# A change to a kernel

A Trainium2 kernel in Tile. Each change is traced through the code before it is run; then its result is given, and at the end why.

## The inputs

From the reference program:

~~~python
D_MODEL = 1024
BATCH = 1
SEQ = 256
DEPTH = 2
GRID_W = 64
CTX_LEN = 256
D_MIX = D_MODEL
N_HEADS_MLA = 8
QK_NOPE_DIM = 64
QK_ROPE_DIM = 32
QK_HEAD_DIM = QK_NOPE_DIM + QK_ROPE_DIM
V_HEAD_DIM = 64
Q_LORA_RANK = 384
KV_LORA_RANK = 256
D_ATTN = N_HEADS_MLA * V_HEAD_DIM
D_CONV = D_MIX // 4
CONV_WIDTH = 31
D_POOL = D_MIX // 4
POOL_WINDOWS = (2, 4, 8, 16)
POOL_GROUP_DIM = D_POOL // len(POOL_WINDOWS)
ROPE_THETA = 10000.0
Q_BLOCK = 128
OFF_Q = 0
OFF_KV = OFF_Q + Q_LORA_RANK
OFF_KR = OFF_KV + KV_LORA_RANK
OFF_CONV = OFF_KR + QK_ROPE_DIM
OFF_POOL = OFF_CONV + 2 * D_CONV
D_IN = OFF_POOL + D_POOL
N_GROUPS = 4
EXPERTS_PER_GROUP = 8
N_EXPERTS = N_GROUPS * EXPERTS_PER_GROUP
TOP_K_IN_GROUP = 2
D_EXPERT = D_MODEL // 4
LN_EPS = 1e-5
RMS_EPS = 1e-6
DEEPNORM_ALPHA = (2 * DEPTH) ** 0.25
DEEPNORM_BETA = (8 * DEPTH) ** -0.25
kernel_name = "hymba_mla_conformer_pool_hmoe_diffusion_trunk"
~~~

The reference program's inputs, by name, type and shape:

~~~text
x: float32 [1, 256, 1024]
c: float32 [1, 1024]
ctx: float32 [1, 256, 1024]
c_ctx: float32 [1024]
w_ada: float32 [2, 1024, 6144]
b_ada: float32 [2, 6144]
w_in: float32 [2, 1024, 1440]
g_q: float32 [2, 384]
w_uq: float32 [2, 384, 768]
g_kv: float32 [2, 256]
w_ukv: float32 [2, 256, 1024]
conv_w: float32 [2, 31, 256]
conv_b: float32 [2, 256]
conv_ln_g: float32 [2, 256]
conv_ln_b: float32 [2, 256]
pool_w: float32 [2, 4, 64, 64]
pool_scale: float32 [2, 256]
w_out: float32 [2, 1024, 1024]
ln1_g: float32 [2, 1024]
ln1_b: float32 [2, 1024]
w_router_group: float32 [2, 1024, 4]
b_router_group: float32 [2, 4]
w_router_expert: float32 [2, 1024, 32]
b_router_expert: float32 [2, 32]
w_gate: float32 [2, 32, 1024, 256]
w_up: float32 [2, 32, 1024, 256]
w_down: float32 [2, 32, 256, 1024]
ln2_g: float32 [2, 1024]
ln2_b: float32 [2, 1024]
~~~

## The kernel

This version passes the check below. Parts that the changes do not touch are left out, as marked.

~~~python
import math
from contextlib import ExitStack
import concourse.bass as bass
import concourse.tile as tile
from concourse import mybir
from concourse.bass import ds
from concourse._compat import with_exitstack
FT = mybir.dt.float32
FR = mybir.dt.float32r
BF = mybir.dt.bfloat16
I32 = mybir.dt.int32
AF = mybir.ActivationFunctionType
OP = mybir.AluOpType
AX = mybir.AxisListType
D = 1024
L = 2
E = 32
NG, EG = 4, 8
H = 8
DE = 256
LN_EPS, RMS_EPS = 1e-5, 1e-6
ALPHA = (2 * L) ** 0.25
QSCALE = 1.0 / math.sqrt(96.0)
CAP = 64
RING = 6
FILL = ((0, 1, 1, 1, 1, 3), (4, 0, 0, 0))
PA = (0, 1)
VP = (5, 7, 9)
SPG = ((2, 4, 6, 10, 12, 14, 16, 18, 20), (2, 4, 6, 10, 12, 14, 16, 20))
SHARE = (0, 1)
@with_exitstack
def trunk(ctx: ExitStack, tc: tile.TileContext, a, out, dbg=None, cap=CAP):
    nc = tc.nc
    V, S, G, T = nc.vector, nc.scalar, nc.gpsimd, nc.tensor
    MP = bass.MemoryType.PSUM
    def dump(name, ap):
        if dbg is not None and name in dbg:
            nc.gpsimd.dma_start(dbg[name], ap)
    per = ctx.enter_context(tc.tile_pool(name="per", bufs=1))
    dr = ctx.enter_context(tc.tile_pool(name="dr", bufs=1, space=bass.MemoryType.DRAM))
    plan = []
    def ada_src(l, sec):
        w = a["w_ada"][l, :, sec * D:(sec + 1) * D].rearrange("(p j) c -> p j c", j=8)
        for jp in range(4):
            plan.append((("ada", l, sec, jp), w[:, 2 * jp:2 * jp + 2, :], (2, D)))
    def in_src(l):
        w = a["w_in"][l].rearrange("(p j) c -> p j c", j=8)
        for n, c0 in (("a", 672), ("g", 928), ("p", 1184)):
            plan.append(((n, l), w[:, :, c0:c0 + 256], (8, 256)))
    def inq_src(l):
        w = a["w_in"][l].rearrange("(p j) c -> p j c", j=8)
        for h in range(2):
            plan.append((("q", l, h), w[:, 4 * h:4 * h + 4, 0:384], (4, 384)))
    def ink_src(l):
        w = a["w_in"][l].rearrange("(p j) c -> p j c", j=8)
        for h in range(2):
            plan.append((("k", l, h), w[:, 4 * h:4 * h + 4, 384:672], (4, 288)))
    def uq_src(l):
        w = a["uq"][l].rearrange("(p j) c -> p j c", j=3)
        for h in range(2):
            plan.append((("uq", l, h), w[:, :, 512 * h:512 * h + 512], (3, 512)))
    def ukv_src(l):
        plan.append((("ukv", l), a["w_ukv"][l].rearrange("(p j) c -> p j c", j=2), (2, 1024)))
    def out_src(l):
        w = a["w_out"][l].rearrange("(b p) c -> p b c", p=128)
        for hf in range(2):
            for bb in (1, 0):
                plan.append((("out", l, hf, bb), w[:, 4 * bb:4 * bb + 4, 512 * hf:512 * hf + 512], (4, 512)))
    def expert(nm, l, pick):
        if nm == "wd":
            return [pick(a["w_down"][l]).rearrange("o (p j) c -> p (o j) c", j=2)]
        h = int(nm[1])
        return [pick(a[w][l]).rearrange("o (p j) c -> p (o j) c", j=8)[:, 4 * h:4 * h + 4, :]
                for w in ("w_gate", "w_up")]
    def exp_src(l):
        def piece(nm, key, pick):
            plan.append(((nm,) + key, lambda: expert(nm, l, pick), (2, 1024)))
        def pair(nm, i):
            for e in (2 * i, 2 * i + 1):
                piece(nm, (l, e), lambda w, e=e: w[e:e + 1])
        def picked(nm):
            piece(nm, ("v",), lambda w: w[ds(extra[0], 1)])
# ... lines 83 to 102 left out
        for key in ((0, 3), (0, 4), (0, 5)) if l == 0 else ((1, 4),):
# ... lines 104 to 111 left out
    issued, done_n, live = [0], [0], {}
    free, retired, extra = [], [], []
    def slot(t):
        free.append(t)
        pump()
    def pump():
        while issued[0] < len(plan) and free:
# ... lines 119 to 133 left out
            issued[0] += 1
    def get(key):
        return live[key][0]
    def done(key):
        assert plan[done_n[0]][0] == key, (key, plan[done_n[0]][0])
        t = live.pop(key)[1]
        done_n[0] += 1
        if not any(t is r for r in retired):
            free.append(t)
        pump()
    cpk = per.tile([128, 17], FT, name="cpk")
# ... lines 145 to 147 left out
    x = per.tile([128, 4, D], FT, name="x")
    cr = per.tile([128, 2178], FT, name="cr")
    cst = cr[:, 0:1154]
    rw = cr[:, 1154:2178].rearrange("p (k c) -> p k c", k=4)
    def first_loads():
        for t in range(4):
            nc.sync.dma_start(x[:, t, :], a["x" if t < 2 else "ctx"][0, 128 * (t % 2):128 * (t % 2) + 128, :])
    for k in range(RING):
        slot(per.tile([128, 2048], FT, name=f"ring{k}"))
# ... lines 157 to 160 left out
    def small(l):
        nc.scalar.dma_start(rw, a["rpack"][l])
        pk = per.tile([128, 655], FT, tag="ppack", name="ppack")
        nc.scalar.dma_start(pk, a["ppack"][l])
        P = {"gq": pk[:, 0:3], "gkv": pk[:, 3:5], "prm": pk[:, 5:75].rearrange("p (b k) -> p b k", b=2),
             "plw": pk[:, 75:331].rearrange("p (b c) -> p b c", b=2),
             "wr": pk[:, 331:619].rearrange("p (j c) -> p j c", j=8), "brb": pk[:, 619:655], "rows": rw}
        return P
    iot = per.tile([128, 512], FT, name="iot")
    G.iota(iot, pattern=[[1, 512]], base=1, channel_multiplier=0, allow_small_or_imprecise_dtypes=True)
    tokid = per.tile([128, 4], FT, name="tokid")
    G.iota(tokid, pattern=[[128, 4]], base=1, channel_multiplier=1, allow_small_or_imprecise_dtypes=True)
    ident = per.tile([128, 128], FT, name="ident")
    V.tensor_scalar(ident, iot[:, :128], tokid[:, 0:1], None, op0=OP.is_equal)
    upper = per.tile([128, 128], BF, name="upper")
    V.tensor_scalar(upper, iot[:, :128], tokid[:, 0:1], None, op0=OP.is_gt)
    ones = per.tile([128, 128], BF, name="ones")
    V.memset(ones, 1.0)
    scw = per.tile([128, 8, 38], FT, name="scw")
    V.memset(scw, 0.0)
    sg = per.tile([128, 2, 8], FT, name="sg")
# ... lines 182 to 185 left out
    d4 = per.tile([128, 4], FT, name="d4")
    G.iota(d4, pattern=[[-1, 4]], base=4, channel_multiplier=0, allow_small_or_imprecise_dtypes=True)
    d8 = per.tile([128, 8], FT, name="d8")
    G.iota(d8, pattern=[[-1, 8]], base=8, channel_multiplier=0, allow_small_or_imprecise_dtypes=True)
    caps = per.tile([128, 7], FT, name="caps")
    G.iota(caps, pattern=[[cap, 7]], base=cap, channel_multiplier=0, allow_small_or_imprecise_dtypes=True)
    nhalf = per.tile([128, 8], FT, name="nhalf")
    V.memset(nhalf, -0.5)
    def rsqrt(dst, src, n):
        G.tensor_tensor(dst, src, nhalf[:, :n], op=OP.pow)
    def big(tag, shape, dt, name):
        return per.tile(shape, dt, tag=tag, name=name)
    def blocks(tag, n, m, dt, name):
        na = (2048 if tag[0] == "c" else 3072) // m
        out_ = []
        for part, k in (("a", min(n, na)), ("b", n - na)):
            if k > 0:
                t = big(tag + part, [128, k, m], dt, name + part)
                out_ += [t[:, i, :] for i in range(k)]
        return out_
    PLACE = {1: (0, 0), 4: (0, 1), 2: (0, 2), 5: (0, 3), 0: (1, 0), 3: (1, 1)}
# ... lines 207 to 209 left out
    def ada_mm(l, sec, ps, j0, j1):
        k = PLACE[sec][1]
        for jq in range(j0, j1):
            w = get(("ada", l, sec, jq))
            for jj in range(2):
                j = 2 * jq + jj
                for q in range(4):
                    T.matmul(ps[32 * q:32 * q + 32, :256], scw[:, j, 6 - 2 * k:38 - 2 * k],
                             w[:, jj, q * 256:q * 256 + 256], start=(j == 0), stop=(j == 7),
                             skip_group_check=True, tile_position=(0, 32 * q))
            done(("ada", l, sec, jq))
    def ada_add(l, sec, ps):
        kind = PLACE[sec][0]
        if (l, kind) not in raw:
            raw[l, kind] = per.tile([128, 256], FT, name=f"raw{l}{kind}")
            V.tensor_copy(raw[l, kind], ps[:, :256])
        else:
            V.tensor_tensor(raw[l, kind], raw[l, kind], ps[:, :256], op=OP.add)
    def ada(l, sec, psum):
        ps = psum()
        ada_mm(l, sec, ps, 0, 4)
        ada_add(l, sec, ps)
    def ada_scales(l, rows, e):
        A = per.tile([128, 256], FT, tag="Arow", name="Arow", bufs=1)
        e.tensor_tensor(A, raw[l, 0], rows[:, 0, :], op=OP.add)
        e.tensor_scalar(A, A, onecol, None, op0=OP.add)
        e.tensor_tensor(A, A, rows[:, 2, :], op=OP.mult)
        return A
    def ada_rows(l, rows):
        A = per.tile([128, 256], FT, tag="Arow", name="Arow", bufs=1)
        B = per.tile([128, 256], FT, tag="Brow", name="Brow", bufs=1)
        V.scalar_tensor_tensor(A, raw[l, 0], onecol, rows[:, 0, :], op0=OP.add, op1=OP.add)
        V.tensor_tensor(B, A, rows[:, 3, :], op=OP.mult)
        V.tensor_tensor(B, B, raw[l, 1], op=OP.add)
        V.tensor_tensor(B, B, rows[:, 1, :], op=OP.add)
        V.tensor_tensor(A, A, rows[:, 2, :], op=OP.mult)
        return A, B
    def ada_channels(A, B):
        out_ = []
        for src in (A, B):
            t = per.tile([128, 8, 32], FT, tag="chan", name="chan", bufs=2)
            V.transpose(t, src.rearrange("p (pl j) -> p j pl", j=8))
            out_.append(t)
        return out_
    def row_to_all(dst, src, r, q0, nq):
        v = src.rearrange("(q r) c -> r q c", r=32)[r:r + 1, q0:q0 + nq]
        nc.sync.dma_start(dst.rearrange("p (q c) -> p q c", q=nq), v.to_broadcast([128, nq, 256]))
    def stats_chain(st, mv, rstd, nmr):
        V.bn_aggr(mv, st)
        V.tensor_scalar(rstd, mv[:, 1:2], LN_EPS, None, op0=OP.add)
        rsqrt(rstd, rstd, 1)
        V.scalar_tensor_tensor(nmr, mv[:, 0:1], -1.0, rstd, op0=OP.mult, op1=OP.mult)
    def mixing(l, P, norm):
        nq = 4 if l == 0 else 2
        NQ = 128 * nq
        ns = nq // 2
        with ExitStack() as cs:
            sb = cs.enter_context(tc.tile_pool(name=f"A{l}", bufs=1, reuse_waits="tile"))
            pp = cs.enter_context(tc.tile_pool(name=f"PA{l}", bufs=8, space=MP, reuse_waits="tile"))
            def psum():
                return pp.tile([128, 512], FT, tag="p", name="p")
            def t2(dt, n=512):
                return sb.tile([128, n], dt, tag="t2", name="t2", bufs=11)
            def wtile(dt):
                return sb.tile([128, 1024], dt, tag="w", name="w", bufs=4)
            lo_n = [0]
            def wsplit(src, n, eng=None):
                hv, lv = (wtile(FR)[:, :n].rearrange("p (a b) -> p a b", a=src.shape[1]) for _ in range(2))
                h_, l_ = (v if len(src.shape) == 3 else v.rearrange("p a (b c) -> p a b c", b=src.shape[2])
                          for v in (hv, lv))
                S.activation(h_, src, AF.Copy)
                lo_n[0] += 1
                (eng or (G if lo_n[0] in SPG[l] else V)).tensor_tensor(l_, src, h_.bitcast(FT), op=OP.subtract)
                return hv, lv
            def mm3(ps, lh, ll, rh, rl, start, stop):
                T.matmul(ps, lh, rh, start=start, stop=False, skip_group_check=True)
                T.matmul(ps, lh, rl, start=False, stop=False, skip_group_check=True)
                T.matmul(ps, ll, rh, start=False, stop=stop, skip_group_check=True)
# ... lines 288 to 302 left out
            hw = per.tile([128, 2, 33], FT, name="hw", tag="hw")
            V.tensor_scalar(hw[:, :, 0:31], prm[:, :, 0:31], 0.5, None, op0=OP.mult)
            V.tensor_scalar(hw[:, :, 31:33], prm[:, :, 32:34], 0.5, None, op0=OP.mult)
            A_, B_ = ada_rows(l, rows)
# ... lines 307 to 335 left out
            def proj_block(src, c):
                wh, wl = wsplit(src[:, :, c * 128:(c + 1) * 128], 1024)
                ps = psum()
                for j in range(8):
                    T.matmul(ps[:, :NQ], wh[:, j, :], hTh[j][:, :NQ], start=(j == 0), stop=False)
                    T.matmul(ps[:, :NQ], wh[:, j, :], hTl[j][:, :NQ], start=False, stop=False)
                    T.matmul(ps[:, :NQ], wl[:, j, :], hTh[j][:, :NQ], start=False, stop=(j == 7))
                return ps
# ... lines 344 to 361 left out
            def conv_taps(b, k0, k1):
                acc = accs[b][:, :NQ].rearrange("p (s c) -> p s c", c=256)
                for k in range(k0, k1):
                    uk = us[b][:, k:k + 542].rearrange("p (s c) -> p s c", c=271)[:, :ns, :256]
                    if k == 0:
                        V.tensor_scalar(acc, uk, hw[:, b, 0:1], prm[:, b, 31:32], op0=OP.mult, op1=OP.add)
                    else:
                        V.scalar_tensor_tensor(acc, uk, hw[:, b, k:k + 1], acc, op0=OP.mult, op1=OP.add)
            pus = [pu_[:, b, :544] for b in range(2)]
            W = 544 if l == 0 else 272
# ... lines 372 to 422 left out
            def rms_T(pss, width, nj, g, dst=None):
                nb = len(pss)
                ss = sb.tile([128, 4], FT, tag="ss", name="ss", bufs=2)
# ... lines 426 to 450 left out
            kr = sb.tile([128, 4, 32], FT, tag="kr", name="kr")
# ... lines 452 to 478 left out
            kt2 = sb.tile([128, 4, 512], FT, tag="kt2", name="kt2")
            KT = [cv1[1][:, 512 * k:512 + 512 * k] for k in range(4)] + [kt2[:, k, :] for k in range(4)]
            QT = [cv0[k][:, o + NQ * e:o + NQ * e + NQ] for k, o in ((1, 0), (0, 1024), (0, 0), (1, 1024))
# ... lines 482 to 495 left out
            def k_pair(hp):
                ps = psum()
                cols = slice(128 * hp, 128 * hp + 128)
                for j in range(2):
                    for n, (x1, x2) in enumerate(((wkh, kT[j][0]), (wkh, kT[j][1]), (wkl, kT[j][0]))):
                        T.matmul(ps, x1[:, j, cols], x2, start=(j == 0 and n == 0), stop=(j == 1 and n == 2))
                S.activation(KT[2 * hp][0:64, :], ps[0:64, :], AF.Copy)
                V.tensor_copy(KT[2 * hp + 1][64:128, :], ps[64:128, :])
            def q_pair(hp):
# ... lines 505 to 516 left out
                if hp % 2:
                    done(("uq", l, hp // 2))
            for hp in range(4):
                k_pair(hp)
# ... lines 521 to 528 left out
            cst = sb.tile([128, 4, 6], FT, tag="cst", name="cst")
            cmv = sb.tile([128, 4, 2], FT, tag="cmv", name="cmv")
            crs = sb.tile([128, 4], FT, tag="crs", name="crs")
            cps = []
            for t in range(nq):
# ... lines 534 to 537 left out
                V.bn_aggr(cmv[:, t, :], cst[:, t, :])
                cps.append(ps)
            V.tensor_scalar(crs[:, :nq], cmv[:, :nq, 1], LN_EPS, None, op0=OP.add)
            rsqrt(crs[:, :nq], crs[:, :nq], nq)
            cns = []
            for t in range(nq):
                n = t2(FT)
                V.tensor_scalar(n[:, :256], cps[t][:, :256], cmv[:, t, 0:1], crs[:, t:t + 1],
                                op0=OP.subtract, op1=OP.mult)
                cns.append(n)
            for b in range(2):
                ps = psum()
# ... lines 550 to 561 left out
            PS, PN, PT = {}, {}, {}
            sm = sb.tile([128, 8, 3, 4], FT, tag="sm", name="sm")
            def scores(h):
# ... lines 565 to 567 left out
                for t in range(2):
                    ps = psum()
                    T.matmul(ps, QT[h][:, t * 128:(t + 1) * 128], KT[h], start=True, stop=True)
                    PS[h].append(ps)
                if nq == 4:
                    ps = psum()
                    for t in range(2):
                        T.matmul(ps[:, t * 256:(t + 1) * 256], QT[h][:, 256 + t * 128:384 + t * 128],
                                 KT[h][:, 256:512], start=True, stop=True, skip_group_check=True)
                    PS[h].append(ps)
                for t in range(2):
                    V.tensor_reduce(sm[:, h, 0, t:t + 1], PS[h][t], op=OP.max, axis=AX.X)
# ... lines 580 to 596 left out
            def p_T(h):
                PT[h] = []
                for c in range(2):
# ... lines 600 to 607 left out
                    else:
                        V.tensor_copy(o, ps)
                    PT[h].append(o)
                if nq == 4:
                    ps = psum()
# ... lines 613 to 617 left out
                    S.activation(o, ps, AF.Copy)
                    PT[h].append(o)
            def pv(h):
                ps = psum()
# ... lines 622 to 638 left out
            def out_part(hf, bi):
                if bi == 0:
                    ops[hf] = [psum() for _ in range(nq)]
                bb = 1 - bi
                w = get(("out", l, hf, bb))
                parts = [wsplit(w[:, 2 * b2:2 * b2 + 2, :], 1024, V) for b2 in range(2)]
                order = [(b2, t) for b2 in range(2) for t in range(nq)]
                if hf == 1 and bi == 1:
                    order = [(b2, t) for t in range(nq) for b2 in range(2)]
                for b2, t in order:
                    wh, wl = parts[b2]
                    for k in range(2):
                        b = 4 * bb + 2 * b2 + k
                        mm3(ops[hf][t], mixh[b][:, t * 128:(t + 1) * 128], mixl[b][:, t * 128:(t + 1) * 128],
                            wh[:, k, :], wl[:, k, :], bi == 0 and b2 == 0 and k == 0,
                            bi == 1 and b2 == 1 and k == 1)
                done(("out", l, hf, bb))
            def bc_row(src, r, dst=None):
                tl = dst or [t2(FT) for _ in range(2)]
                for hf in range(2):
                    row_to_all(tl[hf], src, r, 2 * hf, 2)
                return tl
            def to_dram(r, nm):
                d = dr.tile([128, 256], FT, tag=nm, name=nm)
                nc.sync.dma_start(d, r)
                return d
            wrs, brs = [], []
            def router(A_, B_):
                cA, cB = ada_channels(A_, B_)
                wb = sb.tile([128, ns, 324], FT, tag="wb", name="wb")
# ... lines 669 to 672 left out
                for s in range(ns):
                    w_ = wb[:, s, 0:288].rearrange("p (j c) -> p j c", j=8)
                    V.tensor_tensor(w_, P["wr"], cA[:, :, SC2 + s:SC2 + s + 1].to_broadcast([128, 8, 36]), op=OP.mult)
                    wrs.append(w_)
                brs.append(wb[:ns, 0, 288:324])
                return cA, cB
            fill = {0: (0, 3), 2: (0, 4), 4: (0, 5)} if l == 0 else {2: (1, 4)}
# ... lines 680 to 682 left out
            for h in range(H):
# ... lines 684 to 696 left out
                if h == 5:
                    A_, B_ = ada_rows(l, rows)
                    dA = to_dram(A_, "dA")
            cA, cB = router(A_, B_)
            if l:
# ... lines 702 to 704 left out
                for t in range(nq):
                    for hf in range(2):
                        xs = x[:, t, hf * 512:(hf + 1) * 512]
                        V.scalar_tensor_tensor(xs, xs, ALPHA, lg_[0][hf], op0=OP.mult, op1=OP.mult)
                        V.scalar_tensor_tensor(xs, lg_[1][hf], ALPHA, xs, op0=OP.mult, op1=OP.add)
            gate = [bc_row(dA, G1 + s) for s in range(ns)]
            if ns == 2:
                dB = to_dram(B_, "dB")
                kt2 = sb.tile([128, 4, 512], FT, tag="kt2", name="kt2")
                ga = [bc_row(dA, SC2 + s, [kt2[:, 2 * s + k, :] for k in range(2)]) for s in range(ns)]
                be = [bc_row(dB, SC2 + s) for s in range(ns)]
            st = sb.tile([128, 4, 2, 6], FT, tag="st", name="st")
            for hf in range(2):
# ... lines 718 to 727 left out
                if hf == 0:
                    out_part(1, 0)
            h2h, h2l = (blocks(b, nq, D, FR, "h2") for b in ("c0", "c1"))
            lg = per.tile([128, 4, 36], FT, tag="lg", name="lg")
            h2_, hT_ = (blocks(b, nq, D, FT, "hn") for b in ("b0", "b1"))
            def exact(t):
                h2 = x[:, t, :]
                if ns == 2:
                    h2 = h2_[t]
                    for hf in range(2):
                        cols = slice(hf * 512, (hf + 1) * 512)
                        V.tensor_tensor(h2[:, cols], x[:, t, cols], ga[t // 2][hf], op=OP.mult)
                        (G if t in PA else V).tensor_tensor(h2[:, cols], h2[:, cols], be[t // 2][hf], op=OP.add)
                S.activation(h2h[t], h2, AF.Copy)
                (G if t % 2 else V).tensor_tensor(h2l[t], h2, h2h[t].bitcast(FT), op=OP.subtract)
            for t in range(nq):
                mv = sb.tile([128, 4], FT, tag="mv", name="mv", bufs=4)
# ... lines 745 to 748 left out
            def fill_ada(n):
                for _ in range(min(n, len(todo))):
                    l_, s_, j = todo.pop(0)
                    if j == 0:
                        held[s_] = psum()
                    ada_mm(l_, s_, held[s_], j, j + 1)
# ... lines 755 to 776 left out
            def rt(shape, nm):
                n = math.prod(shape)
                v = scr[:, so[0]:so[0] + n]
                so[0] += n
                if len(shape) == 2:
                    v = v.rearrange("p (a b) -> p a b", a=shape[0])
                elif len(shape) == 3:
                    v = v.rearrange("p (a b c) -> p a b c", a=shape[0], b=shape[1])
                return v
            def keep_(shape, nm, dt=FT):
                return per.tile([128] + shape, dt, tag=f"r_{nm}", name=nm)
# ... lines 788 to 809 left out
            for k in range(2):
# ... lines 811 to 818 left out
                if k == 0:
                    V.scalar_tensor_tensor(e8, ok, -3.0e38, e8, op0=OP.mult, op1=OP.add)
                o.append(ok)
                m.append(mk)
            m8 = rt([nb, 8], "m8")
            V.tensor_tensor(m8, o[0], o[1], op=OP.add)
# ... lines 825 to 858 left out
            C = keep_([nb, 4, 8], "C")
            G.tensor_tensor(C, g1b, c8[:, :, None, :].to_broadcast([128, nb, 4, 8]), op=OP.mult)
            info = keep_([nb, 16, 6], "info", FR)
            Cp = C.rearrange("p b g (i s) -> p b (g i) s", s=2)
            G.tensor_copy(info[:, :, :, 0], tokid[:, :nb, None].to_broadcast([128, nb, 16]))
# ... lines 864 to 876 left out
    def moe(l, h2h, h2l, mod, pos, cnt, C, info, dA):
        last = l == L - 1
        nb = 4 if l == 0 else 2
        ns = nb // 2
        with ExitStack() as cs:
            sb = cs.enter_context(tc.tile_pool(name=f"M{l}", bufs=1, reuse_waits="tile"))
            pp = cs.enter_context(tc.tile_pool(name=f"PM{l}", bufs=1, space=MP, reuse_waits="tile"))
            def pbank(tag):
                return pp.tile([128, 512], FT, tag=tag, name=tag, bufs=2)
            def gu_bank():
                return pp.tile([128, 512], FT, tag="gu", name="gu", bufs=2)
            def rt(shape, nm, dt=FT):
                return sb.tile([128] + shape, dt, tag=f"r_{nm}", name=nm)
            O_h, O_l = (big(b + "a", [128, 3, D], FR, "O") for b in ("b0", "b1"))
            xt_ = sb.tile([128, 8, 256], FT, tag="xt", name="xt")
            XTS = ([xt_[:, 0:4, :], xt_[:, 4:8, :]],
                   [big(b + "b", [128, 4, 256], FT, "xt") for b in ("b0", "b1")])
            GT, IW, XT, O = {}, {}, {}, {}
            def onehot(posv, n, tag="g"):
                g = sb.tile([128, nb, n, 64], FR, tag=tag, name=tag, bufs=1)
                V.tensor_tensor(g, iot[:, None, None, :64].to_broadcast([128, nb, n, 64]),
                                posv[:, :, :, None].to_broadcast([128, nb, n, 64]), op=OP.is_equal)
                return g.rearrange("p b s k -> p b (s k)")
            def slots(key, g, c0, infov):
                pi = pbank("y")
                for t in range(nb):
                    T.matmul(pi[:, :6], g[:, t, c0:c0 + 128], infov[:, t, :], start=(t == 0), stop=(t == nb - 1))
                iw = sb.tile([128, 8], FT, tag="iw", name="iw", bufs=4)
                S.activation(iw[:, :6], pi[:, :6], AF.Copy)
                V.tensor_tensor(iw[0:64, 6:7], iw[0:64, 1:2], iw[0:64, 3:4], op=OP.add)
                V.tensor_tensor(iw[64:128, 6:7], iw[64:128, 2:3], iw[64:128, 4:5], op=OP.add)
                IW[key] = iw
                gt = sb.tile([128, nb * 128], FR, tag="gt", name="gt", bufs=4)
                V.tensor_scalar(gt, iot[:, :nb * 128], iw[:, 0:1], None, op0=OP.is_equal)
                GT[key] = gt
            def gather(key, g, n, part):
                if key != "v":
                    XT[key] = XTS[key % 2]
                ps = pbank("x")
                for jj in range(2):
                    j = 2 * part + jj
                    for t in range(nb):
                        for k, h2 in enumerate((h2h, h2l)):
                            T.matmul(ps[:, jj * 256:jj * 256 + n], h2[t][:, j::8], g[:, t, :n],
                                     start=(t == 0 and k == 0), stop=(t == nb - 1 and k == 1), skip_group_check=True)
                o_, i_ = XT[key][part // 2][:, 2 * (part % 2):2 * (part % 2) + 2, :n], ps.rearrange("p (j c) -> p j c", j=2)[:, :, :n]
                if ns == 1:
                    for jj in range(2):
                        j = 2 * part + jj
                        sc_, sh_ = (m[:, j, SC2:SC2 + 1] for m in mod)
                        if jj:
                            S.activation(o_[:, jj], i_[:, jj], AF.Identity, bias=sh_, scale=sc_)
                        else:
                            V.tensor_scalar(o_[:, jj], i_[:, jj], sc_, sh_, op0=OP.mult, op1=OP.add)
                elif part % 2:
                    S.activation(o_, i_, AF.Copy)
                else:
                    V.tensor_copy(o_, i_)
            def half(gu, xt, o0, ws, h, halves):
                for j in range(4 * h, 4 * h + 4):
                    for s in halves:
                        T.matmul(gu[64 * s:64 * s + 64, :].rearrange("p (g c) -> p g c", g=2),
                                 xt[h][:, j % 4, o0 + 64 * s:o0 + 64 * s + 64],
                                 ws[s].rearrange("p g (j c) -> p g j c", j=4)[:, :, j % 4, :],
                                 start=(j == 0), stop=(j == 7), skip_group_check=True, tile_position=(0, 64 * s))
            def hidden(gu, R, tag="hd"):
                th = sb.tile([128, 256], FT, tag="th", name="th", bufs=1)
                hd = sb.tile([128, 256], FT, tag=tag, name="hd", bufs=1)
                S.activation(th[:R], gu[:R, 0:256], AF.Tanh, scale=0.5)
                V.scalar_tensor_tensor(hd[:R], th[:R], 1.0, gu[:R, 0:256], op0=OP.add, op1=OP.mult)
                V.tensor_tensor(hd[:R], hd[:R], gu[:R, 256:512], op=OP.mult)
                return hd
            def hid_T(hd, R):
                ps = pbank("y")
                for k in range(2):
                    T.transpose(ps[:, k * 128:k * 128 + R], hd[:R, k::2], ident[:R, :R])
                ht = sb.tile([128, 2, 128], FT, tag="ht", name="ht", bufs=1)
                S.activation(ht[:, :, :R], ps[:, :256].rearrange("p (k c) -> p k c", k=2)[:, :, :R], AF.Copy)
                return ht
            def down(key, ht, ws, halves, oh, ol, R):
                w = IW[key][:R, 6:7]
                for hf in range(2):
                    cols = slice(hf * 512, (hf + 1) * 512)
                    ps = pbank("d")
                    for k in range(2):
                        for s in halves:
                            T.matmul(ps[64 * s:64 * s + 64, :], ht[:, k, 64 * s:64 * s + 64],
                                     ws[s][:, k, cols], start=(k == 0), stop=(k == 1),
                                     skip_group_check=True, tile_position=(0, 64 * s))
                    S.activation(oh[:R, cols], ps[:R], AF.Copy, scale=w)
                    V.scalar_tensor_tensor(ol[:R, cols], ps[:R], w, oh[:R, cols].bitcast(FT),
                                           op0=OP.mult, op1=OP.subtract)
            def scatter(t, items, R, eng=(G, G), halves=(0, 1)):
                n = len(items)
                for hf in halves:
                    cols = slice(hf * 512, (hf + 1) * 512)
                    ps = pbank("y")
                    for i, key in enumerate(items):
                        for k in range(2):
                            T.matmul(ps, GT[key][:R, t * 128:(t + 1) * 128], O[key][k][:R, cols],
                                     start=(i == 0 and k == 0), stop=(i == n - 1 and k == 1))
                    tm = sb.tile([128, 512], FT, tag="tm", name="tm", bufs=3)
                    V.tensor_tensor(tm, ps, g2[t // 2][hf], op=OP.mult)
                    eng[hf].tensor_tensor(x[:, t, cols], x[:, t, cols], tm, op=OP.add)
            NP = E // 2
            def ln_rows(c0, n):
                r_ = [sb.tile([128, 256 * n], FT, tag="lnb", name="lnb", bufs=2) for _ in range(2)]
                for t_, r in zip(r_, (LN1G, LN1B)):
                    row_to_all(t_, a["rpack"][l, :, 2, :], r, c0, n)
                return r_
            def residual(r_, c0, n):
# ... lines 988 to 991 left out
                for t in range(nb):
                    e, xs = G if t % 2 else V, x[:, t, cols]
                    if ns == 2:
                        e.tensor_tensor(xs, xs, r_[0], op=OP.mult)
                        e.tensor_tensor(xs, xs, r_[1], op=OP.add)
                    else:
                        V.scalar_tensor_tensor(xs, xs, ALPHA, r_[0], op0=OP.mult, op1=OP.mult)
                        V.scalar_tensor_tensor(xs, r_[1], ALPHA, xs, op0=OP.mult, op1=OP.add)
            def gate2():
                n = 2 * ns
                tl = [sb.tile([128, 256 * n], FT, tag="lnb", name="lnb", bufs=2) for _ in range(2)]
                for k, t_ in enumerate(tl):
                    row_to_all(t_, dA, G2 + k * (ns - 1), 2 * k * (2 - ns), n)
                v = [t_[:, 512 * hf:512 * hf + 512] for t_ in tl for hf in range(ns)]
                return [v[2 * s_:2 * s_ + 2] for s_ in range(ns)]
            r_ = ln_rows(0, 2 * ns)
            more_ = sb.tile([128, 2048], FT, tag="slot", name="slot")
            slot(more_)
            def hot(q):
                return onehot(pos[:, :, 4 * q:4 * q + 4], 4)
            g_ = hot(0)
            ov = sb.tile([128, 32, (128 * nb) // cap - 1], FT, tag="xv", name="ov")
# ... lines 1014 to 1020 left out
            def left():
                V.tensor_scalar(rem, cnt, -float(cap), None, op0=OP.add)
                V.tensor_scalar(posr, pos, -float(cap), None, op0=OP.add)
            def number(ei):
                return nc.values_load(ei[0:1, 0:1], min_val=0, max_val=E - 1)
            def pick():
                e1, mx1, ei, d32 = rt([32], "e1"), rt([1], "mx1"), rt([1], "ei", I32), rt([32], "d32")
                V.tensor_scalar(d32, iot[:, 0:32], -1.0, 33.0, op0=OP.mult, op1=OP.add)
                V.tensor_reduce(mx1, rem, op=OP.max, axis=AX.X)
                V.tensor_scalar(e1, rem, mx1, None, op0=OP.is_equal)
                V.tensor_tensor(e1, e1, d32, op=OP.mult)
                V.tensor_reduce(mx1, e1, op=OP.max, axis=AX.X)
                V.tensor_scalar(e1, e1, mx1, None, op0=OP.is_equal)
                V.tensor_scalar(mx1, mx1, -1.0, 32.0, op0=OP.mult, op1=OP.add)
                V.tensor_copy(ei, mx1)
                return e1, ei
            def weights(ei, ws):
                ev = number(ei)
                for nm, v in zip(("g0", "g1", "wd"), ws):
                    src = expert(nm, l, lambda w: w[ds(ev, 1)])
                    n = 2 // len(src)
                    for k, w in enumerate(src):
                        nc.gpsimd.dma_start(v[:, k * n:k * n + n].rearrange("p a (j c) -> p (a j) c", c=w.shape[2]), w)
            def pass_in(e1, xs):
                eb = e1[:, None, :].to_broadcast([128, nb, 32])
                t32, pv2, wv = rt([nb, 32], "t32"), rt([nb, 2], "pv2"), rt([nb, 1], "wv")
                inf = rt([nb, 6], "inf", FR)
                V.memset(pv2, 0.0)
                V.tensor_tensor(t32, posr, eb, op=OP.mult)
                V.tensor_reduce(pv2[:, :, 0], t32, op=OP.add, axis=AX.X)
                V.tensor_tensor(t32, C.rearrange("p b g e -> p b (g e)"), eb, op=OP.mult)
                V.tensor_reduce(wv[:, :, 0], t32, op=OP.add, axis=AX.X)
                for k in (0, 5):
                    V.tensor_copy(inf[:, :, k], tokid[:, :nb])
                for k in (1, 2):
                    V.tensor_copy(inf[:, :, k:k + 1], wv)
                for k in (3, 4):
                    V.tensor_tensor(inf[:, :, k:k + 1], wv, inf[:, :, 1:2].bitcast(FT), op=OP.subtract)
                V.scalar_tensor_tensor(rem, e1, -float(cap), rem, op0=OP.mult, op1=OP.add)
                V.scalar_tensor_tensor(posr, eb, -float(cap), posr, op0=OP.mult, op1=OP.add)
                go = onehot(pv2, 2, "go")
                slots("o", go, 0, inf)
                for part in range(4):
                    gather(xs, go, 64, part)
            def pass_hidden(w0, w1, xs):
                gu = gu_bank()
                for h, w in enumerate((w0, w1)):
                    half(gu, XT[xs], 0, [w], h, (0,))
                return hidden(gu, 64, "xv")
            def pass_out(hd, wd, oh, ol):
                ht = hid_T(hd, 64)
                down("o", ht, [wd], (0,), oh, ol, 64)
                O["o"] = (oh, ol)
                for t in range(nb):
                    scatter(t, ("o",), 64)
            def xv_rows():
                xv = sb.tile([128, 8, 64], FT, tag="xv", name="xv")
                XT["v"] = [xv[:, 0:4, :], xv[:, 4:8, :]]
            st = sb.tile([128, 4, 2, 6], FT, tag="st", name="st")
            def sum_up():
                for t in range(nb):
                    for hf in range(2):
                        V.bn_stats(st[:, t, hf, :], x[:, t, hf * 512:(hf + 1) * 512])
            def further(n0):
                with tc.If(nov > n0):
                    if n0 == 0:
                        left()
                    with tc.For_i(0, nov - n0, 1):
                        e1, ei = pick()
                        ws = [big(b + "a", [128, 2, 1024], FT, "wv") for b in ("b0", "b1")]
                        ws.append(sb.tile([128, 2, D], FT, tag="xt", name="wd"))
                        weights(ei, ws)
                        oh, ol = (big(b + "b", [128, D], FR, "ov") for b in ("b0", "b1"))
                        xv_rows()
                        pass_in(e1, "v")
                        pass_out(pass_hidden(ws[0], ws[1], "v"), ws[2], oh, ol)
                    sum_up()
            if last:
                left()
                e1_, ei_ = pick()
                extra.append(number(ei_))
                xv_rows()
                slot(sb.tile([128, 2048], FT, tag="fw", name="fw"))
            def part_half(gu, i, h):
                es = [(f"g{h}", l, e) for e in (2 * i, 2 * i + 1)]
                half(gu, XT[i // 2], 128 * (i % 2), [get(e) for e in es], h, (0, 1))
                for e in es:
                    done(e)
                return gu
            def pair_slots(q):
                for k in range(2):
                    slots(2 * q + k, g_, 128 * k, info[:, :, 2 * q + k, :])
            units = []
            def scatters(n):
                for _ in range(min(n, len(units))):
                    t, hf, keys = units.pop(0)
                    scatter(t, keys, 128, halves=(hf,))
            order = ExitStack()
            order.enter_context(tc.manual_schedule(engines={mybir.EngineType.PE}))
            for part in range(4):
                gather(0, g_, 256, part)
            pair_slots(0)
            g_ = hot(1)
            gu_next = part_half(gu_bank(), 0, 0)
            for i in range(NP):
                q, odd = divmod(i, 2)
                more = q + 1 < NP // 2
                if i == NP - 2 and not last:
                    retired.append(more_)
                es = (2 * i, 2 * i + 1)
                gu = gu_next
                hd = hidden(part_half(gu, i, 1), 128)
                def feed(k):
                    if more:
                        gather(q + 1, g_, 256, 2 * odd + k)
                if odd:
                    scatters(nb // 2)
                else:
                    feed(0)
                ht = hid_T(hd, 128)
                if odd:
                    feed(0)
                if i + 1 < NP:
                    gu_next = part_half(gu_bank(), i + 1, 0)
                if odd:
                    scatters(nb // 2)
                    feed(1)
                oh, ol = O_h[:, i % 3, :], O_l[:, i % 3, :]
                down(i, ht, [get(("wd", l, e)) for e in es], (0, 1), oh, ol, 128)
                for e in es:
                    done(("wd", l, e))
                O[i] = (oh, ol)
                if not odd:
                    scatters(nb // 2)
# ... lines 1155 to 1160 left out
                if i < ns - 1 + 2 * (2 - ns):
                    c0, n = 2 * i, 2 * ns
                    residual(r_, c0, n)
                    if ns == 1 and i == 0:
                        r_ = ln_rows(2, 2)
                    else:
                        g2 = gate2()
                if odd and more:
                    units += [(t, hf, (i - 1, i)) for t in range(nb) for hf in range(2)]
                if last and i == VP[0]:
                    pass_in(e1_, "v")
                if last and i == VP[1]:
                    hv = pass_hidden(get(("g0", "v")), get(("g1", "v")), "v")
                    done(("g0", "v"))
                    done(("g1", "v"))
                if last and i == VP[2]:
                    pass_out(hv, get(("wd", "v")), O_h[:, (i + 1) % 3, :], O_l[:, (i + 1) % 3, :])
                    done(("wd", "v"))
            order.close()
            for hf in range(2):
                for t in range(nb):
                    scatter(t, (NP - 2, NP - 1), 128, eng=(V, G), halves=(hf,))
            sum_up()
            if last:
                fw = sb.tile([128, 2, D], FT, tag="fw", name="fw")
                for k, r in enumerate((LN2G, LN2B)):
                    row_to_all(fw[:, k, :], a["rpack"][l, :, 2, :], r, 0, 4)
            else:
                ada(1, 2, lambda: pbank("x"))
            further(1 if last else 0)
            mv = per.tile([128, 4, 4], FT, tag="mvx", name="mvx")
            for t in range(nb):
                stats_chain(st[:, t], mv[:, t, 0:2], mv[:, t, 2:3], mv[:, t, 3:4])
            if last:
                for t in range(nb):
                    for hf in range(2):
                        cols = slice(hf * 512, (hf + 1) * 512)
                        o_t = sb.tile([128, 512], FT, tag="tm", name="o_t", bufs=3)
# ... lines 1199 to 1206 left out
                        nc.sync.dma_start(out[0, t * 128:(t + 1) * 128, cols], o_t)
        return lambda t: S.activation(x[:, t, :], x[:, t, :], AF.Identity, bias=mv[:, t, 3:4], scale=mv[:, t, 2:3])
    norm = None
    for l in range(L):
        if dbg is not None and "stop" in dbg and dbg["stop"] <= 2 * l:
            return
        P = small(l)
        r = mixing(l, P, norm)
        if dbg is not None and "stop" in dbg and dbg["stop"] <= 2 * l + 1:
            return
        norm = moe(l, *r)
_INS = ["x", "c", "ctx", "c_ctx", "w_ada", "b_ada", "w_in", "g_q", "w_uq", "g_kv", "w_ukv", "conv_w", "conv_b",
        "conv_ln_g", "conv_ln_b", "pool_w", "pool_scale", "w_out", "ln1_g", "ln1_b", "w_router_group",
        "b_router_group", "w_router_expert", "b_router_expert", "w_gate", "w_up", "w_down", "ln2_g", "ln2_b"]
_DIRECT = ["x", "ctx", "w_ada", "w_in", "w_ukv", "w_out", "w_gate", "w_up", "w_down"]
# ... lines 1222 to 1246 left out
        def put(t, r, row):
            rp[l, r::32, t, :] = row.reshape(4, 256)
# ... lines 1249 to 1271 left out
def _shape_constants():
# ... lines 1273 to 1276 left out
    def ang(p):
        v = p.astype(np.float32)[:, None] * inv[None, :].astype(np.float32)
        return np.concatenate([v, v], -1)
    g = np.concatenate([ang(t // gw), ang(t % gw)], -1)
    sign = np.tile(np.concatenate([-np.ones(8), np.ones(8)]), 2).astype(np.float32)
# ... lines 1282 to 1300 left out
def kernel(**inputs):
# ... lines 1302 to 1308 left out
    for k, v in vals.items():
        arrays[f"in_{k}_dram"] = v
        args[k] = nc.dram_tensor(f"in_{k}_dram", v.shape, _mybir.dt.from_np(v.dtype), kind="ExternalInput").ap()
    out = nc.dram_tensor("out_0_dram", (1, 256, D), FT, kind="ExternalOutput").ap()
# ... lines 1313 to 1317 left out
~~~

## The check

Each version is built for the chip and then run in the instruction-level simulator with its race detector on. The run must end, and the outputs must be finite and agree with the reference within bounds. A version can fail by a data race, a semaphore race, a deadlock, NaN or inf, wrong values, a read of memory that it has not written, or a refusal by the build. The simulator fills memory that was never written with NaN and refuses most reads of bytes that still belong to an earlier tile. Tile gives a tile its slot at its first write; tiles of one tag take their slots in the order in which the code first writes them, while other ready work may be reordered; a deadlock over slots is found when the kernel is built.

## Change 1, to the kernel above

~~~diff
--- before.py
+++ after.py
@@ -901,12 +901,13 @@
                 pi = pbank("y")
                 for t in range(nb):
                     T.matmul(pi[:, :6], g[:, t, c0:c0 + 128], infov[:, t, :], start=(t == 0), stop=(t == nb - 1))
-                iw = sb.tile([128, 8], FT, tag="iw", name="iw", bufs=4)
+                own = last and key == "o"
+                iw = sb.tile([128, 8], FT, tag="iwo" if own else "iw", name="iw", bufs=1 if own else 4)
                 S.activation(iw[:, :6], pi[:, :6], AF.Copy)
                 V.tensor_tensor(iw[0:64, 6:7], iw[0:64, 1:2], iw[0:64, 3:4], op=OP.add)
                 V.tensor_tensor(iw[64:128, 6:7], iw[64:128, 2:3], iw[64:128, 4:5], op=OP.add)
                 IW[key] = iw
-                gt = sb.tile([128, nb * 128], FR, tag="gt", name="gt", bufs=4)
+                gt = sb.tile([128, nb * 128], FR, tag="gto" if own else "gt", name="gt", bufs=1 if own else 4)
                 V.tensor_scalar(gt, iot[:, :nb * 128], iw[:, 0:1], None, op0=OP.is_equal)
                 GT[key] = gt
             def gather(key, g, n, part):
@@ -950,7 +951,7 @@
                 ps = pbank("y")
                 for k in range(2):
                     T.transpose(ps[:, k * 128:k * 128 + R], hd[:R, k::2], ident[:R, :R])
-                ht = sb.tile([128, 2, 128], FT, tag="ht", name="ht", bufs=1)
+                ht = sb.tile([128, 2, 128], FT, tag="go" if R == 64 else "ht", name="ht", bufs=1)
                 S.activation(ht[:, :, :R], ps[:, :256].rearrange("p (k c) -> p k c", k=2)[:, :, :R], AF.Copy)
                 return ht
             def down(key, ht, ws, halves, oh, ol, R):
@@ -1041,7 +1042,7 @@
                     n = 2 // len(src)
                     for k, w in enumerate(src):
                         nc.gpsimd.dma_start(v[:, k * n:k * n + n].rearrange("p a (j c) -> p (a j) c", c=w.shape[2]), w)
-            def pass_in(e1, xs):
+            def pass_in(e1):
                 eb = e1[:, None, :].to_broadcast([128, nb, 32])
                 t32, pv2, wv = rt([nb, 32], "t32"), rt([nb, 2], "pv2"), rt([nb, 1], "wv")
                 inf = rt([nb, 6], "inf", FR)
@@ -1060,19 +1061,15 @@
                 V.scalar_tensor_tensor(posr, eb, -float(cap), posr, op0=OP.mult, op1=OP.add)
                 go = onehot(pv2, 2, "go")
                 slots("o", go, 0, inf)
-                for part in range(4):
-                    gather(xs, go, 64, part)
+                return go
             def pass_hidden(w0, w1, xs):
                 gu = gu_bank()
                 for h, w in enumerate((w0, w1)):
                     half(gu, XT[xs], 0, [w], h, (0,))
                 return hidden(gu, 64, "xv")
-            def pass_out(hd, wd, oh, ol):
-                ht = hid_T(hd, 64)
+            def pass_out(ht, wd, oh, ol):
                 down("o", ht, [wd], (0,), oh, ol, 64)
                 O["o"] = (oh, ol)
-                for t in range(nb):
-                    scatter(t, ("o",), 64)
             def xv_rows():
                 xv = sb.tile([128, 8, 64], FT, tag="xv", name="xv")
                 XT["v"] = [xv[:, 0:4, :], xv[:, 4:8, :]]
@@ -1092,8 +1089,12 @@
                         weights(ei, ws)
                         oh, ol = (big(b + "b", [128, D], FR, "ov") for b in ("b0", "b1"))
                         xv_rows()
-                        pass_in(e1, "v")
-                        pass_out(pass_hidden(ws[0], ws[1], "v"), ws[2], oh, ol)
+                        go = pass_in(e1)
+                        for part in range(4):
+                            gather("v", go, 64, part)
+                        pass_out(hid_T(pass_hidden(ws[0], ws[1], "v"), 64), ws[2], oh, ol)
+                        for t in range(nb):
+                            scatter(t, ("o",), 64)
                     sum_up()
             if last:
                 left()
@@ -1115,6 +1116,34 @@
                 for _ in range(min(n, len(units))):
                     t, hf, keys = units.pop(0)
                     scatter(t, keys, 128, halves=(hf,))
+            kept, steps = {}, {}
+            def step(i, place, f):
+                steps.setdefault((i, place), []).append(f)
+            def run(i, place):
+                for f in steps.get((i, place), ()):
+                    f()
+            def one_pass():
+                def v_in():
+                    kept["go"] = pass_in(e1_)
+                def v_hidden():
+                    kept["hd"] = pass_hidden(get(("g0", "v")), get(("g1", "v")), "v")
+                    done(("g0", "v"))
+                    done(("g1", "v"))
+                def v_T():
+                    kept["ht"] = hid_T(kept["hd"], 64)
+                def v_out():
+                    pass_out(kept["ht"], get(("wd", "v")), O_h[:, (VP[2] + 1) % 3, :], O_l[:, (VP[2] + 1) % 3, :])
+                    done(("wd", "v"))
+                step(VP[0], "end", v_in)
+                step(VP[1], "end", v_hidden)
+                step(VP[2], "hidden", v_T)
+                step(VP[2], "end", v_out)
+                for k in range(4):
+                    step(VP[0] + 1 + k // 2, ("hidden", "turned")[k % 2], lambda k=k: gather("v", kept["go"], 64, k))
+                    step(VP[2] + 1, ("hidden", "turned")[k % 2],
+                         lambda k=k: scatter(k // 2, ("o",), 64, halves=(k % 2,)))
+            if last:
+                one_pass()
             order = ExitStack()
             order.enter_context(tc.manual_schedule(engines={mybir.EngineType.PE}))
             for part in range(4):
@@ -1137,7 +1166,9 @@
                     scatters(nb // 2)
                 else:
                     feed(0)
+                run(i, "hidden")
                 ht = hid_T(hd, 128)
+                run(i, "turned")
                 if odd:
                     feed(0)
                 if i + 1 < NP:
@@ -1167,15 +1198,7 @@
                         g2 = gate2()
                 if odd and more:
                     units += [(t, hf, (i - 1, i)) for t in range(nb) for hf in range(2)]
-                if last and i == VP[0]:
-                    pass_in(e1_, "v")
-                if last and i == VP[1]:
-                    hv = pass_hidden(get(("g0", "v")), get(("g1", "v")), "v")
-                    done(("g0", "v"))
-                    done(("g1", "v"))
-                if last and i == VP[2]:
-                    pass_out(hv, get(("wd", "v")), O_h[:, (i + 1) % 3, :], O_l[:, (i + 1) % 3, :])
-                    done(("wd", "v"))
+                run(i, "end")
             order.close()
             for hf in range(2):
                 for t in range(nb):
~~~

### Trace

1. The hunks in order.
- `slots`: for `last and key == "o"`, `iw` moves to tag "iwo" and `gt` to tag "gto", one buffer each.
- `hid_T`: `ht` takes tag "go" when `R == 64`, `bufs=1`, shape [128, 2, 128] FT.
- `pass_in`: loses `xs` and its four gathers, returns `go`.
- `pass_out`: takes `ht`, loses `hid_T` and the scatters.
- `further`: the gathers, `hid_T` and scatters are written inline.
- `step`, `run`, `one_pass`: layer 1's extra pass is spread over trips 5 to 10; touches "go", "xv", banks "x", "y", "d", "gu", `O_h`/`O_l`, `x`.
- `run(i, "hidden")` and `run(i, "turned")` around `hid_T(hd, 128)`.
- `run(i, "end")` replaces the three `VP` blocks.

2. The schedule for layer 1, with `nb = 2`, `NP = 16`, `VP = (5, 7, 9)`.
- (5, end): `v_in`.
- (6, hidden): gather 0. (6, turned): gather 1.
- (7, hidden): gather 2. (7, turned): gather 3. (7, end): `v_hidden`.
- (9, hidden): `v_T`. (9, end): `v_out`.
- (10, hidden): k = 0 and 2, so `scatter(0, hf 0)`, `scatter(1, hf 0)`.
- (10, turned): k = 1 and 3, so `scatter(0, hf 1)`, `scatter(1, hf 1)`.
Both lambdas bind `k=k`. t takes 0 and 1, matching `nb = 2`; all four (t, hf) units appear once. Each `kept` entry is set before its reader runs. In layer 0 `steps` is empty and `run` does nothing.

3. Do the gathers fill `XT["v"]` before `half` reads it? Part p writes `XT[key][part // 2][:, 2*(part % 2):+2, :64]`, so parts 0 to 3 cover rows 0 to 7 of `xv`. The last part is traced at (7, turned), the reader at (7, end). `xv_rows()` is called earlier under `if last`; its first write moves from trip 5 to trip 6. The other printed "xv" tile, `ov`, is declared before the loop; its readers are in lines 1014 to 1020, left out. A later first write only gives `ov` more time to release. The gather reads `h2h`, `h2l` (tags c0, c1) and `mod`, which no printed loop line rewrites.

4. Tag "go" has one slot. Order of first writes: the one-hot at (5, end), `ht` at (9, hidden), then the tiles inside `further`. Readers of the one-hot: the `slots` matmuls at trip 5 and the gathers, the last at (7, turned). `ht`'s first write is `S.activation(ht[:, :, :R], ...)`, traced after them, so the wait for release points backward. `ht` is read by `down("o", ...)` at (9, end). Meanwhile the main loop's `hid_T(hd, 128)` uses tag "ht", so two live transposes do not share a slot. Had both used "ht", the main one would wait on a reader traced later; the tag switch removes that cycle. Sizes: one-hot [128, nb, 2, 64] FR is 1024 B at nb = 2 and 2048 B at nb = 4; `ht` is 1024 B. No growth. Both requests say `bufs=1`. One tag holding FR and FT tiles already occurs with "g"-free tags such as `b0a` (FR "O", FT "wv") and the "w" tag takes a dtype argument; the slot is sized by bytes.

5. `ht` bytes: the activation writes `[:, k, :64]`; `down` with `halves = (0,)` reads `ht[:, k, 0:64]`. Only written bytes are read, on all 128 partitions, since the transpose of `hd[:64, k::2]` gives 128 partitions by 64 columns.

6. Tag "xv" also carries `hd` of `pass_hidden`. It is written at (7, end) after `half` has read `xv`, and read by the transposes at (9, hidden), earlier than the old (9, end). Next "xv" tile is in `further`. `th` (one slot) is read within `hidden` at once. That lifetime only shrank.

7. `O_h[:, (9 + 1) % 3, :]` is index 1, the same as before. Who else uses index 1? O[7] and O[10]. Units for (6, 7) are queued at the end of trip 7: four units. Trip 8 (even) has one printed `scatters(1)` after `down`, trip 9 has two before its `down`; that gives three. Four units per two trips demand a fourth call, which lies in lines 1155 to 1160, left out, ahead of the `"end"` position. The position of the write to index 1 is unchanged, so the O[7] readers stand where they stood relative to it. The new question is O[10]: `down(10, ...)` overwrites index 1 in trip 10. The four "o" scatters run at (10, hidden) and (10, turned), both above the line `oh, ol = O_h[:, i % 3, :]...` and `down(i, ...)`. Reads are traced before the overwrite, and the write-after-read edge orders them. The scatters read rows `:64`, which `down("o")` wrote with `R = 64`.

8. `gt` and `iw` for "o" live from trip 5 to trip 10 and 9. In the four-slot tags that longer life could have blocked a later `pair_slots`, whose call sits in the unseen lines; with own tags no other tile competes until `further`. There `slots("o")` again takes "iwo"/"gto", after trip 10's readers, one tile per loop body, read inside the body. Removing "o" from the rings only eases them. `last` is defined at the top of `moe`. In layer 0 `further` keeps "iw"/"gt" with four buffers.

9. PSUM rings, two banks per tag. Every "x", "y" and "d" tile is written, then evacuated within the same helper, so inserting whole helpers between others adds no forward wait. At (9, hidden) two `hid_T` calls take the two "y" banks in turn. At (10, hidden): scatter, scatter, then `hid_T` takes the first bank again, freed by `V.tensor_tensor(tm, ps, g2...)`. That needs a "tm" slot (three), freed by the GpSimd add into `x`. The add waits only on work traced before it, such as the product that writes its `tm` and earlier adds. VectorE holds `hidden`'s ops ahead, which depend on matmuls traced earlier. "gu" at (7, end): `gu_next` for trip 8 holds one bank, trip 7's bank is released by `hidden`; that placement is as before. No cycle forms under the fixed PE order.

10. `x` additions: `g2` is set at trip 1 for layer 1 (`i < 2`), well before trip 10. Moving the "o" adds to trip 10 could at most reorder fp32 sums. `done` order: "g0 v", "g1 v" at (7, end), "wd v" at (9, end), identical, so the assert on `plan` holds.

11. `further` body order: `pass_in`, gathers, `pass_hidden`, `hid_T`, `down`, scatters, as before. Here `ht` follows the one-hot in "go" after the gathers; the next trip's one-hot follows `down`. Sound in sequence.

12. Space in pool M1: "gto" 256 × 4 = 1024 B, "iwo" 32 B. The pool total cannot be formed from the printed lines. At nb = 2 the tags "g", "gt" and "lnb" are half their layer 0 size (2048, 4096 and 4096 B less), against "fw" 8192 B more, so 1056 B roughly fits inside layer 0's peak.

13. No fault that is certain was found. The riskiest new access is the "o" scatter reading `O_h[:, 1]` in trip 10, closed by `run(i, "turned")` standing above `down(i, ...)`. Residual risks are space and the shared "go" tag at build. The version should pass.

Verdict before the run: it passes the check (chance of passing: 80 in 100).

### Result

The version passed the check.

## Why change 1 passed

A near version deadlocked:

~~~text
DeadlockException: Deadlock detected!
Tile fw_8177 (needed by I-8178, InstDMACopy from kernel.py::256) is waiting for a slot of tag 'fw' (without tag= or offset=, a tile's tag is its name) of pool 'M1' (bufs=1); all of that tag's slots are held by fw_6461.
Tile g_7608 (needed by I-7609, InstTensorTensor from kernel.py::897) is waiting for a slot of tag 'g' (without tag= or offset=, a tile's tag is its name) of pool 'M1' (bufs=1); all of that tag's slots are held by g_7389.
Tile ht_7528 (needed by I-7529, InstActivation from kernel.py::955) is waiting for a slot of tag 'ht' (without tag= or offset=, a tile's tag is its name) of pool 'M1' (bufs=1); all of that tag's slots are held by ht_7523.
[cut]
~~~

From that version to this one:

~~~diff
--- before.py
+++ after.py
@@ -952,5 +952,5 @@
                 for k in range(2):
                     T.transpose(ps[:, k * 128:k * 128 + R], hd[:R, k::2], ident[:R, :R])
-                ht = sb.tile([128, 2, 128], FT, tag="ht", name="ht", bufs=1)
+                ht = sb.tile([128, 2, 128], FT, tag="go" if R == 64 else "ht", name="ht", bufs=1)
                 S.activation(ht[:, :, :R], ps[:, :256].rearrange("p (k c) -> p k c", k=2)[:, :, :R], AF.Copy)
                 return ht
~~~

The weakest place is the extra pass's transposed tile. With `VP[2] = 9`, `step(VP[2], "hidden", v_T)` writes it just above the main loop's `ht = hid_T(hd, 128)`, and its only reader, `down("o", ...)` in `v_out`, runs at `run(i, "end")` of the same trip. The tile stays live across the main transpose.

In the near version both used tag "ht" with `bufs=1`. The message shows `ht_7528` waiting for the one slot held by `ht_7523`; the only two "ht" tiles whose lifetimes overlap in the printed code are the main trip's tile and the extra pass's tile at trip 9, and the one line that differs retags the latter. The holder is released only after the `down("o")` matmuls. Under `tc.manual_schedule` on PE those stand behind the main `down(i, ht, ...)`, which needs the waiting tile. The waits on "fw" and "g" likely follow from that cycle. Tile found it while building, so no program came out.

The rule comes from the code and the message: a one-slot tag cannot hold two tiles whose lifetimes overlap in a fixed order. `tag="go" if R == 64 else "ht"` moves the tile to "go", whose one-hot was last read by gather 3 at `run(7, "turned")`, so its wait points backward. In the unchanged kernel `pass_out` ran `hid_T(hd, 64)` and `down` back to back, so "ht" never overlapped.

On a chip. No chip run of this version is shown, and a pass in the simulator leaves that open.

The trace in hindsight. Step 4 decided it: it saw that a shared "ht" would make the main transpose wait on a later reader, the cycle the near version hit. No step's numbers proved false. Step 7 rested on left-out lines for the fourth `scatters` call, and steps 3 and 8 on the unseen readers of `ov` and the unseen `pair_slots` call. Step 7 also named only O[7] and O[10] as users of index 1; O[1], O[4] and O[13] use it too, outside the life of the "o" rows. Step 12 estimated space from four tags only ("g", "gt", "lnb" and "fw"). The pass settles both open doubts of step 13: the 1056 B of "gto" and "iwo" fit, and the build accepts an FR one-hot and an FT `ht` under "go".

To carry over. When a pass is split into steps woven through a loop with a fixed engine order, list every `bufs=1` tag a step writes and check whether the loop writes the same tag before that step's reader runs. One cure is to give such a tile a tag whose previous holder's readers are already traced and which no other tile writes before this tile's own reader.
